# Transformer stack with modulated norms, several attention mixers and feed-forward blocks

A Trainium2 kernel in Tile, and a series of changes to it. Each change is traced through the code, then its result is given.

Weights are loaded in `unit` and split into a high and a low float32r part, and `mm3` sums three products per slab in one PSUM bank. In each mixer `attend` interleaves the score blocks of the next head pair, the value products of the current pair and a filler generator that supplies further projections; while `order(True)` is in force, `queue` chains every matmul to the one traced before it. Modulation values come from the generator `ada_steps(l)`, which `step` advances: 48 reductions fill `mod[l]`, then `self.A[2 * l]` and `self.A[2 * l + 1]` are written, then two groups of four reductions fill `self.bsh[2 * l]` and `self.bsh[2 * l + 1]`. A tile waits for a slot of its tag at its first write, and data dependences follow the order in which the code touches tiles, so a read that the code places before the write has nothing to wait for.

## The inputs

The reference program's inputs, by name, type and shape:

~~~text
x: float32 [1, 512, 1024]
p: float32 [1, 1, 512, 256]
ln_pre_mix: float32 [1, 1024]
w_in: float32 [1, 1024, 2560]
sgu_ln_g: float32 [1, 128]
sgu_ln_b: float32 [1, 128]
w_spatial: float32 [1, 4, 128, 128]
b_spatial: float32 [1, 4, 128]
attn_out_norm: float32 [1, 512]
sgu_out_norm: float32 [1, 512]
w_out: float32 [1, 1024, 1024]
ln_post_mix: float32 [1, 1024]
ln_pre_ffn: float32 [1, 1024]
w_gate_up: float32 [1, 1024, 5632]
w_down: float32 [1, 2816, 1024]
ln_post_ffn: float32 [1, 1024]
w_pe_gate: float32 [1, 1024, 1024]
b_pe_gate: float32 [1, 1024]
w_pe_proj: float32 [1, 256, 1024]
c_2: float32 [1, 1024]
ada_w_2: float32 [2, 1024, 6144]
ada_b_2: float32 [2, 6144]
norm_mix_2: float32 [2, 1024]
norm_ffn_2: float32 [2, 1024]
sb_w_in_2: float32 [1, 1024, 3072]
sb_w_out_2: float32 [1, 1024, 1024]
dsa_w_in_2: float32 [1, 1024, 2760]
dsa_q_norm_2: float32 [1, 128]
dsa_k_norm_2: float32 [1, 128]
dsa_w_uv_2: float32 [1, 16, 128, 64]
dsa_w_out_2: float32 [1, 1024, 1024]
rel_bias_2: float32 [32, 16]
ffn_w_up_2: float32 [2, 1024, 5632]
ffn_conv_w_2: float32 [2, 3, 5632]
ffn_conv_b_2: float32 [2, 5632]
ffn_w_down_2: float32 [2, 2816, 1024]
~~~

## The kernel

This version passes the check below. Parts that the changes do not touch are left out, as marked.

~~~python
import math
from contextlib import ExitStack
import concourse.bass as bass
import concourse.tile as tile
from concourse import mybir
F32 = mybir.dt.float32
F32R = mybir.dt.float32r
BF16 = mybir.dt.bfloat16
AF = mybir.ActivationFunctionType
ALU = mybir.AluOpType
PSUM = bass.MemoryType.PSUM
P = 128
S = 512
NB = S // P
D = 1024
KD = D // P
DFF = 2816
KF = DFF // P
EPS = 1e-6
NEG = -1e30
SENT = -3.0e38
TOPK = 128
AH, SBH, DH, IH = 8, 16, 16, 8
UNIT = 1024
BANKS = {"mm": 3, "sc": 2, "po": 1}
COLS = {}
# ... lines 27 to 36 left out
NCOLS = _n
def t5_buckets():
    out = []
    for n in range(S):
        if n < 16:
            out.append(n)
        else:
            v = 16 + int(math.log(n / 16) / math.log(128 / 16) * 16)
            out.append(min(v, 31))
    return out
class K:
    def __init__(self, tc, a, stop=99):
        self.tc, self.nc, self.a, self.stop = tc, tc.nc, a, stop
        self.n = 0
        self.turn = 0
        self.last = None
    def t(self, pool, shape, dt=F32, tag="t", bufs=None):
        self.n += 1
        return pool.tile(list(shape), dt, name=f"{tag}_{self.n}", tag=tag, bufs=bufs)
    def order(self, on):
        self.last = [] if on else None
    def queue(self, ins):
        if self.last is not None:
            for before in self.last:
                self.tc.add_manual_dep(ins.ins, before.ins.name,
                                       mybir.DependencyInfo(mybir.DependencyClass.NoSync, mybir.DependencyReason.DATA),
                                       reason="issue order")
            self.last = [ins]
    def matmul(self, *args, **kw):
        self.queue(self.nc.tensor.matmul(*args, **kw))
    def transpose(self, *args):
        self.queue(self.nc.tensor.transpose(*args))
    def unit(self, src, widths=(512, 512), eng=None):
        nc = self.nc
        n = sum(widths)
        raw = self.t(self.wp, [P, UNIT], F32, "raw", bufs=4)
        nc.sync.dma_start(raw[:, :n], src[:, :n])
        out, c = [], 0
        for w in widths:
            hi = self.t(self.wp, [P, 512], F32R, "whi", bufs=7)
            lo = self.t(self.wp, [P, 512], F32R, "wlo", bufs=7)
            nc.scalar.copy(hi[:, :w], raw[:, c:c + w])
            (eng or nc.vector).tensor_sub(lo[:, :w], raw[:, c:c + w], hi[:, :w].bitcast(F32))
            out.append((hi, lo))
            c += w
        return out
    def mm3(self, out, wh, wl, xh, xl, start, stop):
        mm = self.matmul
        mm(out, wl, xh, start=start, stop=False)
        mm(out, wh, xh, start=False, stop=False)
        mm(out, wh, xl, start=False, stop=stop)
    def units(self, srcs):
# ... lines 89 to 101 left out
        return out
    def slabs(self, pss, parts, xs, m=P, per=4, ks=None, n=None):
        for _ in self.slab_steps(pss, parts, xs, m, per, ks, n):
            pass
    def slab_steps(self, pss, parts, xs, m=P, per=4, ks=None, n=None):
        n = n or len(xs)
        pause = False
        for k in range(n) if ks is None else ks:
            xh, xl = xs[k]
            s = slice(k % per * m, k % per * m + m)
            for ps, w in zip(pss, parts):
                if pause:
                    yield
                pause = True
                hi, lo = w[k // per]
                self.mm3(ps, hi[:, s], lo[:, s], xh, xl, k == 0, k == n - 1)
    def tokmajor(self, pss, srcs, xs):
        for _ in self.tok_steps(pss, srcs, xs):
            pass
    def tok_steps(self, pss, srcs, xs):
        w = []
        for k in range(KD):
# ... lines 124 to 132 left out
    def bank(self, tag):
        return self.t(self.pp, [P, S], F32, tag, bufs=BANKS[tag])
    def any_ps(self):
        self.turn = (self.turn + 1) % 5
        return self.bank("sc" if self.turn > 2 else "mm")
    def mm_ps(self):
        return self.bank("mm")
    def sc_ps(self):
        return self.bank("sc")
    def tr_ps(self):
        return self.t(self.pp, [P, 2, S], F32, "tt", bufs=1)[:, 0, :]
    def four(self):
        return [self.bank("mm"), self.bank("mm"), self.bank("mm"), self.bank("po")]
    def add_square(self, acc, src, pool=None, tag="acc", eng=None):
        if acc is None:
            return self.square(src, self.t(pool or self.sp, [P, S], F32, tag, bufs=1))
        (eng or self.nc.gpsimd).tensor_add(acc, acc, self.square(src))
        return acc
    def square(self, src, out=None):
        sq = self.t(self.sp, [P, S], F32, "sq", bufs=2) if out is None else out
        self.nc.scalar.activation(sq, src, AF.Square)
        return sq
    def rsqrt(self, x, tag="rc", bufs=3, scale=1.0, pool=None):
        nc = self.nc
        n = x.shape[-1]
# ... lines 158 to 169 left out
        return z
    def stats(self, src, ones, out=None):
        rc = self.norm_cols(src, ones)
        return rc, self.norm_rows(rc, out)
    def norm_cols(self, src, ones):
        nc = self.nc
        pc = self.tr_ps()
        for tb in range(NB):
            self.matmul(pc[:, tb:tb + 1], src[:, tb * P:(tb + 1) * P], ones[:, 0:1], start=True, stop=True)
        ms = self.t(self.sp, [P, NB], F32, "ms", bufs=2)
        nc.vector.tensor_scalar(ms, pc[:, :NB], EPS, None, op0=ALU.add)
        rc = self.t(self.sp, [P, NB], F32, "rc", bufs=3)
        nc.gpsimd.tensor_tensor(rc, ms, self.mhalf[:, :NB], op=ALU.pow)
        return rc
    def norm_rows(self, rc, out=None):
        nc = self.nc
        pb = self.tr_ps()
        for tb in range(NB):
            self.matmul(pb[:, tb * P:(tb + 1) * P], rc[:, tb:tb + 1].to_broadcast([P, P]),
                             self.ident, start=True, stop=True)
        if out == "psum":
            return pb
        if out == "bc":
            R = self.t(self.cp, [P, D], F32, "bc", bufs=1)[:, :S]
        else:
            R = self.t(self.sp, [P, S], F32, "R", bufs=1) if out is None else out
        nc.vector.tensor_copy(R, pb)
        return R
    def split(self, src, i, kind="h", pool=None):
        pool = pool or self.xp
        hi = self.t(pool, [P, S], F32R, f"{kind}h{i}", bufs=1)
        lo = self.t(pool, [P, S], F32R, f"{kind}l{i}", bufs=1)
        self.nc.scalar.copy(hi, src)
        self.nc.vector.tensor_sub(lo, src, hi.bitcast(F32))
        return hi, lo
    def split_scaled(self, src, col, i, kind="h", pool=None):
        pool = pool or self.xp
        tags = (f"hl{2 * i}", f"hl{2 * i + 1}") if kind == "hl" else (f"{kind}h{i}", f"{kind}l{i}")
        hi, lo = (self.t(pool, [P, S], F32R, tag, bufs=1) for tag in tags)
        self.nc.scalar.activation(hi, src, AF.Copy, scale=col)
        self.nc.vector.scalar_tensor_tensor(lo, src, col, hi.bitcast(F32), op0=ALU.mult, op1=ALU.subtract)
        return hi, lo
    def col(self, name, i=0):
        c = COLS[name] + i
        return self.consts[:, c:c + 1]
    def build(self):
        tc, nc, a = self.tc, self.nc, self.a
        with ExitStack() as ctx:
            cp = ctx.enter_context(tc.tile_pool(name="const", bufs=1))
            self.wp = ctx.enter_context(tc.tile_pool(name="w", bufs=1))
            self.xp = ctx.enter_context(tc.tile_pool(name="x", bufs=1))
            self.sp = ctx.enter_context(tc.tile_pool(name="small", bufs=1))
            self.dp = ctx.enter_context(tc.tile_pool(name="dram", bufs=1, space=bass.MemoryType.DRAM))
            self.pp = ctx.enter_context(tc.tile_pool(name="banks", bufs=1, space=PSUM))
            self.cp = cp
            X = [self.t(self.xp, [P, S], F32, f"X{k}") for k in range(KD)]
# ... lines 226 to 245 left out
            self.c_row = self.dp.tile([1, D], F32, name="c_row", tag="c_row")
# ... lines 247 to 251 left out
            X, M, R = self.mixer_a(X)
# ... lines 253 to 270 left out
    def dump(self, X):
        for k in range(KD):
            self.nc.sync.dma_start(self.a["out"][:, k], X[k])
    def mixer_a(self, X):
        tc, nc, a = self.tc, self.nc, self.a
        xs = []
        def take(k):
            if k:
                nc.sync.dma_start(X[k], a["x"][:, k])
            xs.append(self.split_scaled(X[k], self.col("ln_pre_mix", k), k))
            return xs[k]
        with ExitStack() as ctx:
            mp = ctx.enter_context(tc.tile_pool(name="mixa", bufs=1))
            gctx = ctx.enter_context(ExitStack())
            pm2 = gctx.enter_context(tc.tile_pool(name="gate", bufs=1))
# ... lines 286 to 294 left out
            V = []
# ... lines 296 to 326 left out
            RB = self.t(pm2, [P, 4, P], F32, "RB")
# ... lines 328 to 353 left out
            at = ctx.enter_context(tc.tile_pool(name="atta", bufs=1))
# ... lines 355 to 357 left out
            def project(i, j):
                ps = self.mm_ps()
                yield from self.slab_steps([ps], [self.unit(w0[12 + 2 * i + j])], xs)
                if j == 0:
                    self.stack_q(qs[i % 2], ps, -0.125, R0)
                else:
                    ks[i] = self.stack_k(at, ps, R0)
            bias = {}
            def block(h, qb):
                if qb == 0:
                    bias[h] = self.t(at, [P, S], F32, "Bt", bufs=1)
                    nc.vector.scalar_tensor_tensor(bias[h], dist, 2.0 ** (-8.0 * (h + 1.0) / AH), base, op0=ALU.mult, op1=ALU.add)
                L = (qb + 1) * P
                ps = self.sc_ps()
                self.stacked(ps, qs[h // 2 % 2], ks[h // 2], h % 2, qb)
                sb = self.t(at, [P, S], F32, "sb", bufs=2)
                nm = self.t(at, [P, 1], F32, "nm", bufs=3)
                nc.vector.tensor_tensor_reduce(sb[:, :L], ps[:, :L], bias[h][:, S - L:], scale=1.0,
                                               scalar=3.0e38, op0=ALU.add, op1=ALU.min, accum_out=nm)
                return self.softmax(at, sb, nm, L, -1.0)
            def av(i, A):
                o, tr, mul = self.av(at, A, lambda kb, h: V[kb][:, (2 * i + h) * 64:(2 * i + h + 1) * 64], nc.scalar.copy)
                def end():
                    if i < 2:
                        ms[i] = self.split_scaled(o, self.col("attn_out_norm", i), i, "m", mp)
                    else:
                        ms[i] = self.split_scaled(o, self.col("attn_out_norm", i), i, "hl")
                    aacc[0] = self.add_square(aacc[0], o)
                return tr, mul, end
            M, macc = [], None
            def filler():
                for j in (1, 0):
                    yield from project(1, j)
                    yield
                rc = self.norm_cols(sacc, self.ones512)
                for i in (2, 3):
                    for j in (1, 0):
                        yield from project(i, j)
                        if i == 2 and j == 1:
                            Rs = self.norm_rows(rc, self.t(mp, [P, S], F32, "sacc", bufs=1))
                        yield
                for n in range(8):
                    ps = self.mm_ps()
                    yield from self.slab_steps([ps], [self.unit(a["w_out"][n][:, 512:], (512,))], ms[4:])
                    m = self.t(self.xp, [P, S], F32, f"hh{n}", bufs=1)
                    nc.vector.tensor_mul(m, ps, Rs)
                    M.append(m)
                    yield
            for j in (1, 0):
                for _ in project(0, j):
                    pass
            self.attend(AH // 2, block, av, filler(), (18, 16, 14, 12, 12), 8)
            aacc = aacc[0]
            pss = []
            for n in range(3):
                pss.append(self.mm_ps())
                self.slabs(pss[-1:], [self.unit(a["w_out"][n][:, :512], (512,))], ms[:4])
                if n == 0:
                    rc = self.norm_cols(aacc, self.ones512)
                if n == 1:
                    Ra = self.norm_rows(rc, self.t(mp, [P, S], F32, "sacc", bufs=1))
            for n in range(8):
                if n < 3:
                    ps = pss[n]
                else:
                    ps = self.mm_ps()
                    self.slabs([ps], [self.unit(a["w_out"][n][:, :512], (512,))], ms[:4])
                m = self.t(at, [P, S], F32, "sb", bufs=2)
                nc.vector.tensor_mul(m, ps, Ra)
                nc.vector.tensor_add(M[n], M[n], m)
                macc = self.add_square(macc, M[n], eng=nc.vector if n == 7 else None)
                if n:
                    nc.scalar.mul(M[n - 1], M[n - 1], self.col("ln_post_mix", n - 1))
            nc.scalar.mul(M[7], M[7], self.col("ln_post_mix", 7))
        _, R = self.stats(macc, self.ones1k, out="bc")
        return X, M, R
    def attend(self, pairs, block, av, filler, budget, ahead=0):
        A = None
        self.order(True)
        for _ in range(ahead):
            next(filler, None)
        for i in range(-1, pairs):
            nxt, n = [[], []], budget[i + 1]
            if i >= 0:
                tr, mul, end = av(i, A)
            for s in range(8):
                if i + 1 < pairs:
                    nxt[s // NB].append(block(2 * i + 2 + s // NB, s % NB))
                if i >= 0 and s % 2:
                    tr(s // 2)
                    if s > 1:
                        mul(s // 2 - 1)
                for _ in range((s + 1) * n // 8 - s * n // 8):
                    next(filler, None)
            if i >= 0:
                mul(NB - 1)
                end()
            A = nxt
        for _ in filler:
            pass
        self.order(False)
    def stack_q(self, out, src, scale, R=None):
        nc = self.nc
        if R is not None:
            f = self.t(self.sp, [P, S], F32, "sq", bufs=2)
            nc.vector.scalar_tensor_tensor(f, src, scale, R, op0=ALU.mult, op1=ALU.mult)
            src, scale = f, 1.0
        for h in range(2):
            hs, other = slice(h * 64, h * 64 + 64), slice(64 - h * 64, 128 - h * 64)
            nc.scalar.activation(out[hs, h, :], src[hs], AF.Copy, scale=scale)
            nc.vector.scalar_tensor_tensor(out[other, h, :], src[hs], scale, out[hs, h, :].bitcast(F32),
                                           op0=ALU.mult, op1=ALU.subtract)
    def stack_k(self, pool, src, R=None):
        nc = self.nc
        k = self.t(pool, [P, 2, 2, S], F32R, "k", bufs=2)
        if R is not None:
            f = self.t(self.sp, [P, S], F32, "sq", bufs=2)
            nc.vector.tensor_mul(f, src, R)
            src = f
        for h in range(2):
            hs, other = slice(h * 64, h * 64 + 64), slice(64 - h * 64, 128 - h * 64)
            nc.scalar.copy(k[hs, h, 0, :], src[hs])
            nc.vector.tensor_sub(k[hs, h, 1, :], src[hs], k[hs, h, 0, :].bitcast(F32))
            nc.sync.dma_start(k[other, h].bitcast(F32), k[hs, h].bitcast(F32))
        return k
    def stacked(self, ps, q, k, h, qb, stop=True):
        n = max((qb + 1) * P, 256)
        for j in (1, 0):
            self.matmul(ps[:, :n], q[:, h, qb * P:(qb + 1) * P], k[:, h % k.shape[1], j, :n], start=j == 1, stop=stop and j == 0)
    def post(self, X, M, R, k):
        self.nc.vector.tensor_mul(M[k], M[k], R)
        self.nc.vector.tensor_add(X[k], X[k], M[k])
# ... lines 490 to 513 left out
    def softmax(self, pool, sb, nm, L, sign):
        nc = self.nc
        e = self.t(pool, [P, L], F32, f"A{L}", bufs=4)
        den = self.t(pool, [P, 1], F32, "den", bufs=3)
        nc.scalar.activation(e, sb[:, :L], AF.Exp, bias=nm, scale=sign, accum_out=den)
        rd = self.t(pool, [P, 1], F32, "rd", bufs=2)
        nc.vector.reciprocal(rd, den)
        nc.vector.tensor_scalar(e, e, rd, None, op0=ALU.mult)
        return e
    def av(self, pool, A, V, copy):
        nc = self.nc
        out, at = self.bank("po"), {}
        def tr(kb):
            n = S - kb * P
            pt = self.t(self.pp, [P, 2, S], F32, "tt", bufs=1)
            for h in range(2):
                for qb in range(kb, NB):
                    self.transpose(pt[:, h, (qb - kb) * P:(qb - kb + 1) * P], A[h][qb][:, kb * P:(kb + 1) * P], self.ident)
            at[kb] = self.t(pool, [P, 2, S], F32, "AT", bufs=2)
            if copy is None:
                nc.vector.tensor_copy(at[kb][:, 0, :n], pt[:, 0, :n])
                nc.scalar.copy(at[kb][:, 1, :n], pt[:, 1, :n])
            else:
                copy(at[kb][:, :, :n], pt[:, :, :n])
        def mul(kb):
            for h in range(2):
                self.matmul(out[h * 64:h * 64 + 64, kb * P:], V(kb, h), at[kb][:, h, :S - kb * P], start=kb == 0, stop=kb == NB - 1)
        return out, tr, mul
    def ffn_a(self, X, M, R):
        tc, nc, a = self.tc, self.nc, self.a
        acc, xs = None, []
        with tc.tile_pool(name="ffn", bufs=1) as fp:
# ... lines 546 to 553 left out
            _, R = self.stats(acc, self.ones1k)
# ... lines 555 to 587 left out
            _, R = self.stats(macc, self.ones1k, out="psum")
            E = []
# ... lines 590 to 608 left out
            for n in range(8):
                if n == 0:
                    self.slabs(ps, w, xs)
                elif n > 3:
                    ps = [self.mm_ps()]
                    self.slabs(ps, [self.unit(a["w_pe_gate"][n])], xs)
                g = self.t(fp, [P, S], F32, "g", bufs=2)
                nc.scalar.activation(g, ps.pop(0), AF.Sigmoid, bias=self.col("b_pe_gate", n))
                nc.vector.tensor_mul(g, g, E[n])
                nc.vector.tensor_add(X[n], X[n], g)
                self.finish(X, n, 0)
                self.step()
    def down(self, src, hs):
        ps = self.any_ps()
        w = self.unit(src[:, :1024]) + self.unit(src[:, 1024:2048]) + self.unit(src[:, 2048:], (512, 256))
        self.slabs([ps], [w], hs)
        return ps
    def broadcast_row(self, src):
        cb = self.t(self.cp, [P, D], F32, "bc", bufs=1)
        self.nc.sync.dma_start(cb, src)
        return cb
    def step(self, n=1):
        for _ in range(n):
            next(self.ada, None)
    def dots(self, jobs):
        nc, raw = self.nc, None
        for i, (src, row, out) in enumerate(jobs):
            raw = self.t(self.wp, [P, D], F32, "ada", bufs=1)
            nc.sync.dma_start(raw, src)
            yield
            nc.vector.tensor_tensor_reduce(raw, raw, row, scale=1.0, scalar=0.0, op0=ALU.mult, op1=ALU.add, accum_out=out)
    def ada_steps(self, l):
        nc, a = self.nc, self.a
        cb = self.broadcast_row(bass.AP(tensor=self.c_row.tensor, offset=self.c_row.offset, ap=[[0, P], [1, D]]))
        mod = self.mod[l]
        yield from self.dots([(a["ada_w"][l, f], cb, mod[:, f:f + 1]) for f in range(48)])
        c = COLS[f"ada_b{l}"]
        nc.vector.tensor_add(mod, mod, self.consts[:, c:c + 48])
        for j, norm in enumerate(("norm_mix", "norm_ffn")):
            c = COLS[f"{norm}{l}"]
            nc.vector.scalar_tensor_tensor(self.A[2 * l + j], mod[:, 24 * j + 8:24 * j + 16], 1.0, self.consts[:, c:c + KD],
                                           op0=ALU.add, op1=ALU.mult)
        pt = self.tr_ps()
        self.transpose(pt[:48, :P], mod, self.ident)
        rows = self.t(self.sp, [P, S], F32, "sq", bufs=2)[:48, :P]
        nc.scalar.copy(rows, pt[:48, :P])
        flat = self.dp.tile([48, P], F32, name=f"mods{l}", tag=f"mods{l}")
        nc.sync.dma_start(flat, rows)
        for j in range(2):
            b = 2 * l + j
            sh = self.broadcast_row(bass.AP(tensor=flat.tensor, offset=flat.offset + 24 * j * P, ap=[[0, P], [1, D]]))
            yield from self.dots([(a["w_first"][b, i], sh, self.bsh[b][:, i:i + 1]) for i in range(4)])
    def begin(self):
        self.acc, self.xd = None, []
    def finish(self, X, n, b):
        self.xd.append(self.split_scaled(X[n], self.A[b][:, n:n + 1], n))
        self.acc = self.add_square(self.acc, X[n])
    def residual(self, X, n, ps, l, gate, b):
        self.nc.vector.scalar_tensor_tensor(X[n], ps, self.mod[l][:, gate * 8 + n:gate * 8 + n + 1], X[n],
                                            op0=ALU.mult, op1=ALU.add)
        if b < 4:
            self.finish(X, n, b)
        else:
            self.nc.sync.dma_start(self.a["out"][:, n], X[n])
    def enter(self, X, b, ws):
        nc = self.nc
        pss = [self.bank("mm"), self.bank("mm"), self.bank("sc"), self.bank("po")]
        w = self.units(ws)
        self.slabs(pss, w, self.xd, ks=range(0, 2))
        rc = self.norm_cols(self.acc, self.ones1k)
        self.slabs(pss, w, self.xd, ks=range(2, 4))
        R = self.norm_rows(rc)
        self.slabs(pss, w, self.xd, ks=range(4, KD))
        def slab(i, out=None, raw=False):
            u = self.t(self.sp, [P, S], F32, "sq", bufs=2) if out is None else out
            nc.vector.tensor_mul(u, pss[i], R)
            if raw:
                return u, self.bsh[b][:, i:i + 1]
            nc.scalar.activation(u, u, AF.Identity, bias=self.bsh[b][:, i:i + 1])
            return u
        mod, sh = self.mod[b // 2], 24 * (b % 2)
        def operand(pool, tag):
            xs = []
            for k in range(KD):
                hi = self.t(self.xp, [P, S], F32R, f"hh{k}", bufs=1)
                lo = self.t(self.xp, [P, S], F32R, f"hl{k}", bufs=1)
                f = self.t(pool, [P, S], F32, tag(k), bufs=1)
                (nc.gpsimd if k % 4 else nc.vector).tensor_mul(f, X[k], R)
                nc.vector.tensor_scalar(f, f, self.A[b][:, k:k + 1], mod[:, sh + k:sh + k + 1], op0=ALU.mult, op1=ALU.add)
                nc.scalar.copy(hi, f)
                nc.vector.tensor_sub(lo, f, hi.bitcast(F32))
                xs.append((hi, lo))
            return xs
        return slab, operand
    def project(self, X, src, ms, l, gate, b):
        state = {}
        def start(k):
            if not state:
                state.update(ps=[self.mm_ps() for _ in range(3)], w=self.units([src[i] for i in range(3)]), k=0)
            for j in range(state["k"], k):
                yield from self.slab_steps(state["ps"], state["w"], ms, ks=[j], n=KD)
                yield
            state["k"] = k
        def fourth(k):
            state["ps"].append(self.sc_ps())
            state["w"].append(self.unit(src[3]))
            yield from self.slab_steps(state["ps"][3:], state["w"][3:], ms, ks=range(k), n=KD)
            yield
        def rest():
            self.begin()
            ps, w = state["ps"], state["w"]
            self.slabs(ps, w, ms, ks=range(state["k"], KD))
            for n in range(KD):
                if not ps:
                    ps = [self.mm_ps()]
                    self.slabs(ps, [self.unit(src[n])], ms)
                self.residual(X, n, ps.pop(0), l, gate, b)
                self.step()
        return start, fourth, rest
    def mixer_sb(self, X):
        tc, nc, a = self.tc, self.nc, self.a
        with tc.tile_pool(name="sb", bufs=1) as mp:
            w = a["sb_w_in"]
            slab, operand = self.enter(X, 0, [w[8 + i] for i in range(4)])
            identb = self.t(mp, [P, P], BF16, "identb")
            nc.vector.tensor_copy(identb, self.ident)
            dmask = self.t(mp, [P, S], F32, "keep", bufs=2)[:, :P]
# ... lines 736 to 741 left out
            V = [self.t(mp, [P, 1024], F32, f"v{tb}") for tb in range(NB)]
            qs, ks = [self.t(mp, [P, 2, S], F32R, f"qs{b}") for b in range(2)], {}
            def take(i, j, src):
                if j == 0:
                    self.stack_q(qs[i % 2], src, 0.125)
                else:
                    ks[i] = self.stack_k(mp, src)
            xs = operand(mp, lambda k: f"mh{k}" if k < 6 else f"ml{k - 6}")
            for i in range(2):
                for j in range(2):
                    take(i, j, slab(2 * i + j))
            def values(half, pv):
                yield from self.tok_steps(pv, [w[4 * half + i] for i in range(4)], xs)
                for tb in range(NB):
                    nc.scalar.copy(V[tb][:, half * 512:(half + 1) * 512], pv[tb])
            ms = []
            def block(h, qb):
                L = (qb + 1) * P
                ps = self.sc_ps()
                self.stacked(ps, qs[h // 2 % 2], ks[h // 2], h % 2, qb, False)
                self.matmul(ps[:, L - P:L], identb, dmaskb, start=False, stop=True)
                keep = self.t(mp, [P, S], F32, "keep", bufs=2)
                nc.scalar.activation(keep[:, :L], ps[:, :L], AF.Sigmoid, scale=-1.0)
                beta = self.t(mp, [P, L], F32, f"A{L}", bufs=4)
                nc.scalar.activation(beta, ps[:, :L], AF.Sigmoid)
                nc.vector.tensor_tensor_scan(keep[:, :L][:, ::-1], keep[:, :L][:, ::-1], zero.to_broadcast([P, L]), 1.0,
                                             op0=ALU.mult, op1=ALU.add)
                nc.gpsimd.tensor_mul(beta[:, :L - 1], beta[:, :L - 1], keep[:, 1:L])
                return beta
            def av(i, A):
                o, tr, mul = self.av(mp, A, lambda kb, h: V[kb][:, (2 * i + h) * 64:(2 * i + h + 1) * 64], None if i == 7 else nc.vector.tensor_copy)
                def end():
                    if i < 6:
                        ms.append(self.split(o, i, "m", mp))
                        return
                    m = self.t(mp, [P, 2, 2, S], F32R, "k", bufs=2)
                    nc.scalar.copy(m[:, 0, 0, :], o)
                    nc.vector.tensor_sub(m[:, 0, 1, :], o, m[:, 0, 0, :].bitcast(F32))
                    ms.append((m[:, 0, 0, :], m[:, 0, 1, :]))
                return tr, mul, end
            def filler():
                tt = self.t(self.pp, [P, 2, S], F32, "tt", bufs=1)
                yield from values(1, [tt[:, 0, :], tt[:, 1, :], self.bank("po"), self.mm_ps()])
                yield
                for i in range(2, 8):
                    for j in (1, 0):
                        pq = self.mm_ps()
                        yield from self.slab_steps([pq], [self.unit(w[8 + 2 * i + j])], xs)
                        take(i, j, pq)
                        yield
                yield from start(KD - 1)
                yield from fourth(KD - 1)
            for _ in values(0, [self.mm_ps(), self.mm_ps(), self.mm_ps(), self.sc_ps()]):
                pass
            start, fourth, rest = self.project(X, a["sb_w_out"], ms, 0, 2, 1)
            self.attend(SBH // 2, block, av, filler(), (38, 16, 16, 16, 16, 16, 10, 12, 16))
            self.step(100)
            self.ada = self.ada_steps(1)
            rest()
    def ffn_conv(self, X, l):
        tc, nc, a = self.tc, self.nc, self.a
        with tc.tile_pool(name="ffn", bufs=1) as fp:
            w = a["ffn_w_up"][l]
            cc = self.t(fp, [P, 4, 44], F32, "conv")
            nc.sync.dma_start(cc, a["conv"][l])
            slab, operand = self.enter(X, 2 * l + 1, [w[i] for i in range(4)])
            xs = operand(fp, lambda k: f"Hh{14 + k}")
            hs = []
            for n in range(KF):
                ys = []
                for j in range(2):
                    if n < 2:
                        ps = slab(2 * n + j)
                    else:
                        ps = self.any_ps()
                        self.slabs([ps], [self.unit(w[2 * n + j])], xs)
                        self.step()
                    f = j * KF + n
                    y = self.t(fp, [P, S], F32, "gu"[j], bufs=2)
                    tap = [cc[:, t, f:f + 1] for t in range(3)]
                    nc.scalar.activation(y, ps, AF.Identity, bias=cc[:, 3, f:f + 1], scale=tap[2])
                    for d in (1, 2):
                        nc.vector.scalar_tensor_tensor(y[:, d:], ps[:, :S - d], tap[2 - d], y[:, d:], op0=ALU.mult, op1=ALU.add)
                    ys.append(y)
                g, u = ys
                nc.scalar.activation(g, g, AF.Silu)
                nc.gpsimd.tensor_mul(g, g, u)
                hs.append(self.split(g, n, "H", fp))
            self.begin()
            for n in range(8):
                ps = self.down(a["ffn_w_down"][l, n], hs)
                self.step()
                self.residual(X, n, ps, l, 5, 2 * l + 2)
    def mixer_dsa(self, X):
        tc, nc, a = self.tc, self.nc, self.a
        with ExitStack() as ctx:
            Tw = self.Tw
            mp = ctx.enter_context(tc.tile_pool(name="dsa", bufs=1))
            w = a["dsa_w_in"]
            slab, operand = self.enter(X, 2, [w[i] for i in range(4)])
            xs = operand(mp, lambda k: f"q{8 + k}")
            lat = slab(0, self.t(mp, [P, S], F32, "q13"))
            def index_query(i, u, bias):
                q = self.t(mp, [P, 2, S], F32R, f"v{i}")
                for h in range(2):
                    hs, other = slice(h * 64, h * 64 + 64), slice(64 - h * 64, 128 - h * 64)
                    nc.scalar.activation(q[hs, h, :], u[hs], AF.Identity, bias=bias[hs])
                    nc.vector.scalar_tensor_tensor(q[other, h, :], u[hs], bias[hs], q[hs, h, :].bitcast(F32),
                                                   op0=ALU.add, op1=ALU.subtract)
                return q
            qi = [index_query(i, *slab(1 + i, raw=True)) for i in range(3)]
            pq = self.mm_ps()
            self.slabs([pq], [self.unit(w[4])], xs)
            q = self.t(mp, [P, 2, S], F32R, "v3")
            self.stack_q(q, pq, 1.0)
# ... lines 857 to 875 left out
            for qb in range(1, NB):
                L = (qb + 1) * P
                isc = self.t(mp, [P, L], F32, f"isc{qb}")
                for h in range(IH):
# ... lines 880 to 883 left out
                    if h == 0:
                        nc.vector.tensor_scalar(isc[:, :L], r[:, :L], wi[:, qb, 0:1], None, op0=ALU.mult)
                    else:
                        nc.vector.scalar_tensor_tensor(isc[:, :L], r[:, :L], wi[:, qb, h:h + 1], isc[:, :L],
                                                       op0=ALU.mult, op1=ALU.add)
                nc.gpsimd.affine_select(isc[:, L - P:L], isc[:, L - P:L], pattern=[[-1, P]], compare_op=ALU.is_ge,
                                        fill=NEG, base=0, channel_multiplier=1)
                work[qb] = isc
            def rounds(n):
                for _ in range(n):
                    for qb in range(1, NB):
                        L = (qb + 1) * P
                        m8 = self.t(mp, [P, 8], F32, "m8", bufs=8)
                        nc.vector.max(m8, work[qb][:, :L])
                        nc.vector.match_replace(work[qb][:, :L], m8, work[qb][:, :L], SENT)
            ones32 = self.t(mp, [P, 32], F32, "ones32")
            nc.vector.memset(ones32, 1.0 / DH / 8)
            Q, rq = [], []
            def query(h, n):
                pq = self.mm_ps()
                yield from self.slab_steps([pq], [self.unit(w[6 + h], eng=nc.gpsimd)], xs)
                q = self.t(mp, [P, S], F32, f"q{h}")
                nc.scalar.copy(q, pq)
                Q.append(q)
                rounds(n)
            def norms(h):
                rows = self.t(self.sp, [P, S], F32, "R", bufs=1)
                for j in range(4):
                    sq = self.square(Q[h - 3 + j])
                    yield
                    pn, js = self.sc_ps(), slice(j * 32, (j + 1) * 32)
                    self.matmul(pn[js], ones32, sq, start=True, stop=True)
                    nc.scalar.copy(rows[js], pn[js])
                yield
                yield
                pt = self.sc_ps()
                for qb in range(NB):
                    self.transpose(pt[:, qb * P:(qb + 1) * P], rows[:, qb * P:(qb + 1) * P], self.ident)
                ms_ = self.t(mp, [P, NB, 4], F32, "qms", bufs=2)
                nc.vector.tensor_scalar(ms_, pt.rearrange("p (b j r) -> p b j r", b=NB, j=4)[:, :, :, 0], EPS, None, op0=ALU.add)
                r_ = self.rsqrt(ms_.rearrange("p b j -> p (b j)"), f"rq{h // 4}", 1, 128.0 ** -0.5, mp)
                rq.append(r_.rearrange("p (b j) -> p b j", b=NB))
            for h in range(4):
                for _ in query(h, 2):
                    pass
            for _ in norms(3):
                pass
            Rk = self.t(mp, [P, S], F32, "bm", bufs=2)
            self.stats(self.square(lat), self.ones128, out=Rk)
            gg = self.t(mp, [P, 1], F32, "gg")
            nc.vector.tensor_mul(gg, self.col("dsa_q_norm"), self.col("dsa_k_norm"))
            kn = self.t(mp, [P, S], F32, "kn")
            nc.vector.scalar_tensor_tensor(kn, lat, gg, Rk, op0=ALU.mult, op1=ALU.mult)
            lh = self.t(mp, [P, S], F32R, "q14")
            ll = self.t(mp, [P, S], F32R, "q15")
            nc.scalar.copy(lh, lat)
            nc.vector.tensor_sub(ll, lat, lh.bitcast(F32))
            wu = self.unit(a["dsa_w_uv"])
            V = [self.t(mp, [P, 1024], F32, f"v{tb}") for tb in range(NB)]
            for half in range(2):
                for tb in range(NB):
                    ts = slice(tb * P, (tb + 1) * P)
                    ps = self.mm_ps()
                    self.mm3(ps, lh[:, ts], ll[:, ts], wu[half][0], wu[half][1], True, True)
                    nc.scalar.copy(V[tb][:, half * 512:(half + 1) * 512], ps)
            for h in range(4, 8):
                for _ in query(h, 2):
                    pass
            for _ in norms(7):
                pass
            pick = [None] * NB
            for qb in range(NB):
                L = (qb + 1) * P
                if qb == 0:
                    pk_ = self.t(mp, [P, L], F32, "pick0")
                    nc.vector.memset(pk_, 0.0)
                else:
                    pk_ = work[qb]
                    nc.vector.tensor_scalar(pk_[:, :L], work[qb][:, :L], SENT, NEG, op0=ALU.not_equal, op1=ALU.mult)
                nc.gpsimd.affine_select(pk_[:, L - P:L], pk_[:, L - P:L], pattern=[[-1, P]], compare_op=ALU.is_ge,
                                        fill=NEG, base=0, channel_multiplier=1)
                pick[qb] = pk_
            ms = []
            Ts = {}
            def block(h, qb):
                if qb == 0:
                    Ts[h] = self.t(mp, [P, S], F32, "Th", bufs=2)
                    nc.sync.dma_start(Ts[h], bass.AP(tensor=Tw.tensor, offset=Tw.offset + h * 1024, ap=[[1, P], [1, S]]))
                L = (qb + 1) * P
                ps = self.sc_ps()
                self.matmul(ps[:, :L], Q[h][:, qb * P:(qb + 1) * P], kn[:, :L], start=True, stop=True)
                bm = self.t(mp, [P, S], F32, "bm", bufs=2)
                nc.gpsimd.tensor_add(bm[:, :L], Ts[h][:, :L][:, ::-1], pick[qb][:, :L])
                sb = self.t(mp, [P, S], F32, "sb", bufs=2)
                nc.vector.scalar_tensor_tensor(sb[:, :L], ps[:, :L], rq[h // 4][:, qb, h % 4:h % 4 + 1], bm[:, :L],
                                               op0=ALU.mult, op1=ALU.add)
                nm = self.t(mp, [P, 1], F32, "nm", bufs=4)
                nc.vector.tensor_reduce(nm, sb[:, :L], axis=mybir.AxisListType.X, op=ALU.max, negate=True)
                return self.softmax(mp, sb, nm, L, 1.0)
            def av(i, A):
                o, tr, mul = self.av(mp, A, lambda kb, h: V[kb][:, (2 * i + h) * 64:(2 * i + h + 1) * 64], nc.scalar.copy)
                def end():
                    hi = self.t(mp, [P, S], F32R, f"q{2 * i}")
                    lo = self.t(mp, [P, S], F32R, f"q{2 * i + 1}")
                    nc.scalar.copy(hi, o)
                    nc.vector.tensor_sub(lo, o, hi.bitcast(F32))
                    ms.append((hi, lo))
                return tr, mul, end
            def filler():
                norm = iter(())
                for h in range(8, 16):
                    for _ in query(h, 0):
                        yield
                        next(norm, None)
                    yield
                    if h in (11, 15):
                        norm = norms(h)
                for _ in start(KD - 1):
                    yield
                    next(norm, None)
                yield from fourth(KD - 1)
            start, fourth, rest = self.project(X, a["dsa_w_out"], ms, 1, 2, 3)
            self.attend(DH // 2, block, av, filler(), (14, 12, 12, 10, 12, 12, 5, 5, 12))
            rest()
    def rel_bias(self, pool):
        nc, a = self.nc, self.a
        rb = self.t(self.cp, [DH, 32], F32, "rb")
        nc.gpsimd.dma_start(rb, a["rel_bias"])
        row = self.t(pool, [P, 2, S], F32, "AT", bufs=2).rearrange("p a b -> p (a b)")[:DH]
        b = t5_buckets()
        runs = []
        for x in range(1024):
            v = b[min(max(x - P + 1, 0), S - 1)]
            if runs and runs[-1][0] == v:
                runs[-1][2] = x + 1
            else:
                runs.append([v, x, x + 1])
        for v, x0, x1 in runs:
            nc.gpsimd.tensor_copy(row[:, x0:x1], rb[:, v:v + 1].to_broadcast([DH, x1 - x0]))
        self.Tw = self.dp.tile([DH, 1024], F32, name="Tw", tag="Tw")
        nc.gpsimd.dma_start(self.Tw, row)
def lay_out(i):
    import numpy as np
    def c(x):
        return np.ascontiguousarray(x)
    def fm(w):
        k, n = w.shape
        return c(w.reshape(k // P, P, n // P, P).transpose(2, 1, 0, 3).reshape(n // P, P, k))
    def tm(w):
        m = w.shape[1] // 512
        return c(w.reshape(4, 2, P, m, 512).transpose(3, 0, 2, 1, 4).reshape(4 * m, P, 1024))
    def pairs(a, b):
        return c(np.stack([fm(a), fm(b)], 1).reshape(-1, P, a.shape[0]))
    def cols(v):
        return v.reshape(-1, P).T
# ... lines 1039 to 1085 left out
def kernel(_stop=99, **inputs):
# ... lines 1087 to 1091 left out
    for name, v in lay_out(inputs).items():
        arrays[f"in_{name}"] = v
        args[name] = nc.dram_tensor(f"in_{name}", v.shape, mybir.dt.from_np(v.dtype), kind="ExternalInput").ap()
    args["out"] = nc.dram_tensor("out_x", (P, KD, S), F32, kind="ExternalOutput").ap()
# ... lines 1096 to 1101 left out
~~~

## The check

Each version is built for the chip and then run in the instruction-level simulator with its race detector on. The run must end, and the outputs must be finite and agree with the reference within bounds. A version can fail by a data race (a PSUM bank conflict among them), a semaphore race, a deadlock, NaN or inf, wrong values, a read of memory that it has not written, or a refusal by the build. The simulator fills memory that was never written with NaN and refuses most reads of bytes that still belong to an earlier tile. Tile gives a tile its slot at its first write; tiles of one tag take their slots in the order in which the code first writes them, while other ready work may be reordered; a deadlock over slots is found when the kernel is built.

## Change 1, to the kernel above

~~~diff
--- before.py
+++ after.py
@@ -907,16 +907,16 @@
                 Q.append(q)
                 rounds(n)
             def norms(h):
-                rows = self.t(self.sp, [P, S], F32, "R", bufs=1)
+                pn = self.mm_ps()
                 for j in range(4):
                     sq = self.square(Q[h - 3 + j])
                     yield
-                    pn, js = self.sc_ps(), slice(j * 32, (j + 1) * 32)
-                    self.matmul(pn[js], ones32, sq, start=True, stop=True)
-                    nc.scalar.copy(rows[js], pn[js])
+                    self.matmul(pn[j * 32:(j + 1) * 32, :], ones32, sq, start=True, stop=True)
+                rows = self.t(mp, [P, S], F32, "bm", bufs=2)
+                nc.scalar.copy(rows, pn)
                 yield
                 yield
-                pt = self.sc_ps()
+                pt = self.mm_ps()
                 for qb in range(NB):
                     self.transpose(pt[:, qb * P:(qb + 1) * P], rows[:, qb * P:(qb + 1) * P], self.ident)
                 ms_ = self.t(mp, [P, NB, 4], F32, "qms", bufs=2)
~~~

The change makes `norms` gather its four row sums in one "mm" bank held across yields, copy them once into a "bm" tile, and transpose into another "mm" bank. Two things are to be checked: whether `pn` and `pt` can get "mm" slots beside the three that `start` holds under the forced matmul order, and whether `rows` shares the two "bm" slots with `block` without a cycle.

In the filler, `norms(15)` is created just before `start(KD - 1)` and is resumed after each of its yields. First `start` writes `ps[0]`. On the next turn `norms` only squares and `start` writes `ps[1]`. On the third, `norms` issues its first matmul into `pn`, and `start` then reaches its first matmul into `ps[2]`. Tag "mm" has three slots, now held by `ps[0]`, `ps[1]` and `pn`.

`ps[0]` and `ps[1]` stay open until `rest`. `pn` is released by `nc.scalar.copy(rows, pn)`, which needs the matmuls for `j` = 1, 2, 3. `queue` chains each of those behind the matmul into `ps[2]`. That matmul waits for a slot, the slot waits for `pn`, and `pn` waits for matmuls behind it: the circle is closed. `pt` would want a further bank beside `start`'s three, but it is traced only on the seventh resumption of `norms`.

On "bm", `rows` and one `block` tile, which is consumed inside its own call, fit the two slots. The deadlock lies in "mm".

Verdict: it deadlocks.

Result: the version deadlocked.

~~~text
DeadlockException: Deadlock detected!
Tile raw_3448_14016 (needed by I-14017, InstDMACopy from kernel.py::73) is waiting for a slot of tag 'raw' of pool 'w' (bufs=4); all of that tag's slots are held by raw_3395_13778, raw_3421_13887, raw_3430_13930, raw_3439_13973.
Tile Th_3287_13491 (needed by I-13492, InstDMACopy from kernel.py::971) is waiting for a slot of tag 'Th' of pool 'dsa' (bufs=2); all of that tag's slots are held by Th_3209_13272, Th_3254_13405.
Tile whi_3398_13784 (needed by I-13786, InstTensorCopy from kernel.py::78) is waiting for a slot of tag 'whi' of pool 'w' (bufs=7); all of that tag's slots are held by whi_3195_13239, whi_3197_13243, whi_3199_13247, whi_3201_13251, whi_3203_13255, whi_3205_13259, whi_3396_13780.
[cut]
~~~

## Change 2, to the kernel above

~~~diff
--- before.py
+++ after.py
@@ -636,7 +636,8 @@
             raw = self.t(self.wp, [P, D], F32, "ada", bufs=1)
             nc.sync.dma_start(raw, src)
             yield
-            nc.vector.tensor_tensor_reduce(raw, raw, row, scale=1.0, scalar=0.0, op0=ALU.mult, op1=ALU.add, accum_out=out)
+            self.tc.keep_in_program_order(
+                nc.vector.tensor_tensor_reduce(raw, raw, row, scale=1.0, scalar=0.0, op0=ALU.mult, op1=ALU.add, accum_out=out))
     def ada_steps(self, l):
         nc, a = self.nc, self.a
         cb = self.broadcast_row(bass.AP(tensor=self.c_row.tensor, offset=self.c_row.offset, ap=[[0, P], [1, D]]))
~~~

The change passes the `tensor_tensor_reduce` instruction in `dots` to `self.tc.keep_in_program_order` and leaves its operands as they were. Two things are to be checked: whether the fixed order leaves no cycle with the single "ada" slot and the other tiles Vector work waits for, and whether each reduction still reads `raw` and `row` only after their loads.

On resuming, `dots` runs the reduction of a job before it asks for the next `raw`. In traced order one "ada" tile is therefore live at a time, and its successor waits for a reduction traced earlier. The kept order adds order edges in that same direction, a later instruction behind an earlier one. A circle needs some earlier Vector instruction that waits for a later reduction.

The rows do not supply one: `cb` and then the two `sh` tiles take the single "bc" slot in turn, each after the last instruction that reads its predecessor. `pt` is read by one copy and `rows` by one DMA, both before the next yield. `ada_steps(1)` begins after `self.step(100)` has drained the first generator. No printed line gives the circle its backward edge.

`nc.sync.dma_start(raw, src)` and the load in `broadcast_row` stand before the reduction that reads them, and its operands are unchanged. Both read-after-write dependences are still recorded, so the reduction waits until both loads have completed.

Verdict: it passes the check.

Result: the version passed the check.

## Change 3, to the kernel above

~~~diff
--- before.py
+++ after.py
@@ -723,7 +723,6 @@
                     ps = [self.mm_ps()]
                     self.slabs(ps, [self.unit(src[n])], ms)
                 self.residual(X, n, ps.pop(0), l, gate, b)
-                self.step()
         return start, fourth, rest
     def mixer_sb(self, X):
         tc, nc, a = self.tc, self.nc, self.a
@@ -815,7 +814,7 @@
                     else:
                         ps = self.any_ps()
                         self.slabs([ps], [self.unit(w[2 * n + j])], xs)
-                        self.step()
+                        self.step(0 if n < 5 else 1 + j)
                     f = j * KF + n
                     y = self.t(fp, [P, S], F32, "gu"[j], bufs=2)
                     tap = [cc[:, t, f:f + 1] for t in range(3)]
@@ -830,7 +829,7 @@
             self.begin()
             for n in range(8):
                 ps = self.down(a["ffn_w_down"][l, n], hs)
-                self.step()
+                self.step(2)
                 self.residual(X, n, ps, l, 5, 2 * l + 2)
     def mixer_dsa(self, X):
         tc, nc, a = self.tc, self.nc, self.a
~~~

The change removes the `step` call from `rest`, skips steps for `n < 5` in the `ffn_conv` up loop, takes more per later pass, and takes two per down pass. Two things are to be checked: whether `ada_steps(1)` has written `self.A[2]` before the first `residual` of `ffn_conv(X, 0)`, and whether `self.bsh[3]` is complete before `ffn_conv(X, 1)` reads it.

`self.ada = self.ada_steps(1)` still stands in `mixer_sb` after `self.step(100)`, and `rest` no longer advances it, so the generator enters `ffn_conv(X, 0)` with no step taken. `dots` yields before each of its 48 reductions, which puts the writes of `self.A[2]` and `self.A[3]` on step 49. In the up loop `n` from 2 to 4 takes none, and each of the 17 values from 5 to 21 takes 1 + 2. After `n = 20` the count is 48, `n = 21` brings it to 51, and the first down pass makes it 53 before `residual`. `self.A[2]` is written before `finish` reads it.

After step 49 come two groups of four jobs. The last reduction into `self.bsh[2]` runs on step 53 and the last into `self.bsh[3]` on step 57. The eight down passes take 16, for 67 in all, so both are complete inside `ffn_conv(X, 0)`. `rest` in `mixer_dsa` needs no step, and later steps meet an exhausted generator, where `next(self.ada, None)` does nothing.

Verdict: it passes the check.

Result: the version passed the check.

## Change 4, on top of change 2

~~~diff
--- before.py
+++ after.py
@@ -649,6 +649,8 @@
             c = COLS[f"{norm}{l}"]
             nc.vector.scalar_tensor_tensor(self.A[2 * l + j], mod[:, 24 * j + 8:24 * j + 16], 1.0, self.consts[:, c:c + KD],
                                            op0=ALU.add, op1=ALU.mult)
+        for _ in range(3):
+            yield
         pt = self.tr_ps()
         self.transpose(pt[:48, :P], mod, self.ident)
         rows = self.t(self.sp, [P, S], F32, "sq", bufs=2)[:48, :P]
@@ -724,7 +726,6 @@
                     ps = [self.mm_ps()]
                     self.slabs(ps, [self.unit(src[n])], ms)
                 self.residual(X, n, ps.pop(0), l, gate, b)
-                self.step()
         return start, fourth, rest
     def mixer_sb(self, X):
         tc, nc, a = self.tc, self.nc, self.a
@@ -796,8 +797,6 @@
                 pass
             start, fourth, rest = self.project(X, a["sb_w_out"], ms, 0, 2, 1)
             self.attend(SBH // 2, block, av, filler(), (38, 16, 16, 16, 16, 16, 10, 12, 16))
-            self.step(100)
-            self.ada = self.ada_steps(1)
             rest()
     def ffn_conv(self, X, l):
         tc, nc, a = self.tc, self.nc, self.a
@@ -807,6 +806,8 @@
             nc.sync.dma_start(cc, a["conv"][l])
             slab, operand = self.enter(X, 2 * l + 1, [w[i] for i in range(4)])
             xs = operand(fp, lambda k: f"Hh{14 + k}")
+            if l == 0:
+                self.ada = self.ada_steps(1)
             hs = []
             for n in range(KF):
                 ys = []
@@ -824,6 +825,8 @@
                     for d in (1, 2):
                         nc.vector.scalar_tensor_tensor(y[:, d:], ps[:, :S - d], tap[2 - d], y[:, d:], op0=ALU.mult, op1=ALU.add)
                     ys.append(y)
+                    if n >= KF // 2 and j == 0:
+                        self.step()
                 g, u = ys
                 nc.scalar.activation(g, g, AF.Silu)
                 nc.gpsimd.tensor_mul(g, g, u)
@@ -947,8 +950,8 @@
                     ps = self.mm_ps()
                     self.mm3(ps, lh[:, ts], ll[:, ts], wu[half][0], wu[half][1], True, True)
                     nc.scalar.copy(V[tb][:, half * 512:(half + 1) * 512], ps)
-            for h in range(4, 8):
-                for _ in query(h, 2):
+            for h in range(4, 9):
+                for _ in query(h, 2 if h < 8 else 0):
                     pass
             for _ in norms(7):
                 pass
@@ -992,7 +995,7 @@
                 return tr, mul, end
             def filler():
                 norm = iter(())
-                for h in range(8, 16):
+                for h in range(9, 16):
                     for _ in query(h, 0):
                         yield
                         next(norm, None)
@@ -1004,7 +1007,7 @@
                     next(norm, None)
                 yield from fourth(KD - 1)
             start, fourth, rest = self.project(X, a["dsa_w_out"], ms, 1, 2, 3)
-            self.attend(DH // 2, block, av, filler(), (14, 12, 12, 10, 12, 12, 5, 5, 12))
+            self.attend(DH // 2, block, av, filler(), (10, 10, 10, 11, 11, 12, 5, 5, 12))
             rest()
     def rel_bias(self, pool):
         nc, a = self.nc, self.a
~~~

The change adds three yields to `ada_steps`, starts `ada_steps(1)` in `ffn_conv`, redistributes `step` calls, and moves `query(8, 0)` ahead of `attend` with new budgets. Two things are to be checked: whether `ada_steps(1)` runs its last reduction into `self.bsh[3]` before `ffn_conv(X, 1)` reads that column, and whether `rq[h // 4]` is appended before each `block(h, qb)` uses it.

With three bare yields after the writes of `self.A`, the steps of `ada_steps(1)` fall as follows: 49 writes `self.A[2]`, 52 starts the first group of four jobs, 56 completes `self.bsh[2]`, and 60 runs the fourth reduction into `self.bsh[3]`. The generator starts in `ffn_conv(X, 0)`. The up loop gives 40 steps, and `n >= KF // 2 and j == 0` adds 11, for 51. Eight down passes with one step each make 59. `rest` no longer steps, so the printed code takes none in `mixer_dsa`.

In `ffn_conv(X, 1)`, `slab(3)` for `n = 1`, `j = 1` reads `self.bsh[3][:, 3:4]`. No step precedes it there, since the loop steps only from `n = 2`. The column's only reduction is step 60, one short, so the activation reads bytes never written.

In the other place `Q[8]` is ready early, `rq[2]` is appended on filler call 32 and `block(8, 0)` follows call 41; `rq[3]` comes on call 64 and `block(12, 0)` follows that call. That place holds, but the missing step remains.

Verdict: it reads memory that it has not written, or goes out of bounds.

Result: the version read memory that it had not written, or went out of bounds.

~~~text
RuntimeError: Attempt to read data for sbuf tensor bsh3_26_112 (id: 31) accessed memory that's uninitialized
~~~

## Change 5, on top of change 3

This one passes the check and is taken as given; a later change starts from it.

~~~diff
--- before.py
+++ after.py
@@ -636,7 +636,8 @@
             raw = self.t(self.wp, [P, D], F32, "ada", bufs=1)
             nc.sync.dma_start(raw, src)
             yield
-            nc.vector.tensor_tensor_reduce(raw, raw, row, scale=1.0, scalar=0.0, op0=ALU.mult, op1=ALU.add, accum_out=out)
+            self.tc.keep_in_program_order(
+                nc.vector.tensor_tensor_reduce(raw, raw, row, scale=1.0, scalar=0.0, op0=ALU.mult, op1=ALU.add, accum_out=out))
     def ada_steps(self, l):
         nc, a = self.nc, self.a
         cb = self.broadcast_row(bass.AP(tensor=self.c_row.tensor, offset=self.c_row.offset, ap=[[0, P], [1, D]]))
@@ -648,6 +649,8 @@
             c = COLS[f"{norm}{l}"]
             nc.vector.scalar_tensor_tensor(self.A[2 * l + j], mod[:, 24 * j + 8:24 * j + 16], 1.0, self.consts[:, c:c + KD],
                                            op0=ALU.add, op1=ALU.mult)
+        for _ in range(3):
+            yield
         pt = self.tr_ps()
         self.transpose(pt[:48, :P], mod, self.ident)
         rows = self.t(self.sp, [P, S], F32, "sq", bufs=2)[:48, :P]
@@ -794,8 +797,6 @@
                 pass
             start, fourth, rest = self.project(X, a["sb_w_out"], ms, 0, 2, 1)
             self.attend(SBH // 2, block, av, filler(), (38, 16, 16, 16, 16, 16, 10, 12, 16))
-            self.step(100)
-            self.ada = self.ada_steps(1)
             rest()
     def ffn_conv(self, X, l):
         tc, nc, a = self.tc, self.nc, self.a
@@ -805,6 +806,8 @@
             nc.sync.dma_start(cc, a["conv"][l])
             slab, operand = self.enter(X, 2 * l + 1, [w[i] for i in range(4)])
             xs = operand(fp, lambda k: f"Hh{14 + k}")
+            if l == 0:
+                self.ada = self.ada_steps(1)
             hs = []
             for n in range(KF):
                 ys = []
~~~

## Change 6, to the kernel above

~~~diff
--- before.py
+++ after.py
@@ -388,21 +388,18 @@
             def filler():
                 for j in (1, 0):
                     yield from project(1, j)
-                    yield
                 rc = self.norm_cols(sacc, self.ones512)
                 for i in (2, 3):
                     for j in (1, 0):
                         yield from project(i, j)
                         if i == 2 and j == 1:
                             Rs = self.norm_rows(rc, self.t(mp, [P, S], F32, "sacc", bufs=1))
-                        yield
                 for n in range(8):
                     ps = self.mm_ps()
                     yield from self.slab_steps([ps], [self.unit(a["w_out"][n][:, 512:], (512,))], ms[4:])
                     m = self.t(self.xp, [P, S], F32, f"hh{n}", bufs=1)
                     nc.vector.tensor_mul(m, ps, Rs)
                     M.append(m)
-                    yield
             for j in (1, 0):
                 for _ in project(0, j):
                     pass
~~~

The change removes three bare yields from the `mixer_a` filler, so each `next` may finish one product and begin the following one. Two things are to be checked: whether `stack_k` for a later pair can wait for a "k" slot that earlier-pair `block` calls still read without a cycle, and whether `qs[i % 2]` is rewritten only after every `block` of its previous pair.

`slab_steps` on one bank yields 7 times over the eight slabs of `xs`, so without the bare yields a projection ends on every seventh call of `next`, starting with call 8. `stack_k` for pairs 1, 2 and 3 runs on calls 8, 22 and 36, and `stack_q` on calls 15, 29 and 43. "k" has two slots. Call 22 falls between `block(1, 2)` and `block(1, 3)`, so `ks[2]` must wait for the slot of `ks[0]`; call 36 likewise precedes three blocks that read `ks[1]`.

Neither wait closes a circle. The blocks still to come need their own `qs`, `ks` and "sc" bank, and the matmuls chained before them are project chunks, those of `norm_rows` on call 22, `tr` and `mul`, none of which reads the waiting tile. The product's bank is already copied into `f`, one of two "sq" slots. The blocks run and release the slot.

`qs[0]` is rewritten on call 29, after pair 0's last block, which follows call 23. `qs[1]` is rewritten on call 43, after pair 1's last block, which follows call 40. Pairs 1, 2 and 3 start after calls 26, 42 and 56, with their operands ready.

Verdict: it passes the check.

Result: the version passed the check.

## Change 7, on top of change 2

~~~diff
--- before.py
+++ after.py
@@ -724,7 +724,6 @@
                     ps = [self.mm_ps()]
                     self.slabs(ps, [self.unit(src[n])], ms)
                 self.residual(X, n, ps.pop(0), l, gate, b)
-                self.step()
         return start, fourth, rest
     def mixer_sb(self, X):
         tc, nc, a = self.tc, self.nc, self.a
@@ -807,6 +806,8 @@
             nc.sync.dma_start(cc, a["conv"][l])
             slab, operand = self.enter(X, 2 * l + 1, [w[i] for i in range(4)])
             xs = operand(fp, lambda k: f"Hh{14 + k}")
+            if l == 0:
+                self.ada = self.ada_steps(1)
             hs = []
             for n in range(KF):
                 ys = []
@@ -816,7 +817,7 @@
                     else:
                         ps = self.any_ps()
                         self.slabs([ps], [self.unit(w[2 * n + j])], xs)
-                        self.step()
+                        self.step(1 + j * (n % 2))
                     f = j * KF + n
                     y = self.t(fp, [P, S], F32, "gu"[j], bufs=2)
                     tap = [cc[:, t, f:f + 1] for t in range(3)]
~~~

The change removes the `step` call from `rest`, replaces `self.ada` with a fresh `ada_steps(1)` in `ffn_conv`, and takes an extra up-loop step on odd `n`. Two things are to be checked: whether `self.A[2]` is written before the first `residual` of `ffn_conv(X, 0)` reads it, and whether all of `self.bsh[3]` is written before `ffn_conv(X, 1)` reads it.

`mixer_sb` still runs `self.step(100)` and creates `ada_steps(1)`, but `rest` takes no step, so that generator is never entered. `ffn_conv(X, 0)` replaces it by a fresh one, and no work is lost or done twice. The 48 jobs of the first `dots` put the write of `self.A[2]` on step 49. In the up loop each of the 20 values of `n` from 2 takes two steps, and the ten odd ones from 3 to 21 take a third when `j` is 1: 50 steps. The first down pass makes 51 before `residual`, so `finish` reads a written `self.A[2]`.

Eight jobs follow the first 48, so `self.bsh[2]` is complete on step 53 and the last reduction into `self.bsh[3]` is step 57. The down passes add 8 to the 50, for 58. Both rows are whole before `mixer_dsa` enters, and therefore before `slab(3)` of `ffn_conv(X, 1)`. The test `l == 0` keeps the second call from making another generator, and its steps meet an exhausted one.

Verdict: it passes the check.

Result: the version passed the check.

## Change 8, on top of change 5

~~~diff
--- before.py
+++ after.py
@@ -649,8 +649,6 @@
             c = COLS[f"{norm}{l}"]
             nc.vector.scalar_tensor_tensor(self.A[2 * l + j], mod[:, 24 * j + 8:24 * j + 16], 1.0, self.consts[:, c:c + KD],
                                            op0=ALU.add, op1=ALU.mult)
-        for _ in range(3):
-            yield
         pt = self.tr_ps()
         self.transpose(pt[:48, :P], mod, self.ident)
         rows = self.t(self.sp, [P, S], F32, "sq", bufs=2)[:48, :P]
@@ -817,7 +815,7 @@
                     else:
                         ps = self.any_ps()
                         self.slabs([ps], [self.unit(w[2 * n + j])], xs)
-                        self.step(0 if n < 5 else 1 + j)
+                        self.step()
                     f = j * KF + n
                     y = self.t(fp, [P, S], F32, "gu"[j], bufs=2)
                     tap = [cc[:, t, f:f + 1] for t in range(3)]
@@ -825,6 +823,8 @@
                     for d in (1, 2):
                         nc.vector.scalar_tensor_tensor(y[:, d:], ps[:, :S - d], tap[2 - d], y[:, d:], op0=ALU.mult, op1=ALU.add)
                     ys.append(y)
+                    if n >= KF // 2 and j == 0:
+                        self.step()
                 g, u = ys
                 nc.scalar.activation(g, g, AF.Silu)
                 nc.gpsimd.tensor_mul(g, g, u)
@@ -948,8 +948,8 @@
                     ps = self.mm_ps()
                     self.mm3(ps, lh[:, ts], ll[:, ts], wu[half][0], wu[half][1], True, True)
                     nc.scalar.copy(V[tb][:, half * 512:(half + 1) * 512], ps)
-            for h in range(4, 8):
-                for _ in query(h, 2):
+            for h in range(4, 9):
+                for _ in query(h, 2 if h < 8 else 0):
                     pass
             for _ in norms(7):
                 pass
@@ -993,7 +993,7 @@
                 return tr, mul, end
             def filler():
                 norm = iter(())
-                for h in range(8, 16):
+                for h in range(9, 16):
                     for _ in query(h, 0):
                         yield
                         next(norm, None)
@@ -1005,7 +1005,7 @@
                     next(norm, None)
                 yield from fourth(KD - 1)
             start, fourth, rest = self.project(X, a["dsa_w_out"], ms, 1, 2, 3)
-            self.attend(DH // 2, block, av, filler(), (14, 12, 12, 10, 12, 12, 5, 5, 12))
+            self.attend(DH // 2, block, av, filler(), (10, 10, 10, 11, 11, 12, 5, 5, 12))
             rest()
     def rel_bias(self, pool):
         nc, a = self.nc, self.a
~~~

The change removes three yields from `ada_steps`, redistributes up-loop steps in `ffn_conv`, and moves `query(8, 0)` ahead of `attend` with a smaller total budget. Two things are to be checked: whether `ada_steps(1)` writes `self.A[2]` and `self.bsh[3]` before their first readers, and whether the filler appends `Q[h]` and `rq[h // 4]` before each `block(h, qb)` reads them.

Without the bare yields `ada_steps` writes its two `self.A` tiles on step 49, completes its first `bsh` row on step 53 and its second on step 57. In `ffn_conv(X, 0)` the up loop takes 40 steps, plus 11 for `n` from 11 to 21: 51, already past 49. Down passes of two add 16, for 67, so `self.A[2]` and `self.bsh[3]` precede their readers. `ada_steps(0)` gets the same steps as in the version it starts from and needs three fewer.

The filler now begins at `h = 9`. A query takes eight calls, so `Q[h]` is appended on call 8 × (`h` − 8), and `Q[15]` on call 56. `norms(11)` is created on call 25, and its seventh resumption, on call 32, appends `rq[2]`. `norms(15)` is created on call 57 and appends `rq[3]` on call 64.

`block(8, 0)` follows 10 + 10 + 10 + 11 = 41 calls. `block(12, 0)` follows 41 + 11 + 12 = 64, just after `rq[3]`. `block(14, 0)` follows 69. `start` uses `ms[6]` from call 75, and `end` appends it after call 74.

Verdict: it passes the check.

Result: the version passed the check.

## Change 9, to the kernel above

~~~diff
--- before.py
+++ after.py
@@ -648,6 +648,8 @@
             c = COLS[f"{norm}{l}"]
             nc.vector.scalar_tensor_tensor(self.A[2 * l + j], mod[:, 24 * j + 8:24 * j + 16], 1.0, self.consts[:, c:c + KD],
                                            op0=ALU.add, op1=ALU.mult)
+        for _ in range(3):
+            yield
         pt = self.tr_ps()
         self.transpose(pt[:48, :P], mod, self.ident)
         rows = self.t(self.sp, [P, S], F32, "sq", bufs=2)[:48, :P]
@@ -830,7 +832,7 @@
             self.begin()
             for n in range(8):
                 ps = self.down(a["ffn_w_down"][l, n], hs)
-                self.step()
+                self.step(2)
                 self.residual(X, n, ps, l, 5, 2 * l + 2)
     def mixer_dsa(self, X):
         tc, nc, a = self.tc, self.nc, self.a
~~~

The change adds three bare yields to `ada_steps` before its transpose and takes two steps instead of one per down pass of `ffn_conv`. Two things are to be checked: whether `ada_steps(0)` still fills `self.bsh[0]` before `mixer_sb` reads it, and whether `ada_steps(1)` writes `self.A[2]` and `self.bsh[3]` before their first readers.

`finish(X, 0, 0)` in the last loop of `ffn_a` reads `self.A[0]`, whose printed writer is `ada_steps(0)` on its 49th step. The kernel it changes passes, so 49 steps precede that read, and the loop's eight `self.step()` calls make at least 57. The new yields come after the `self.A` writes, so step 49 is unmoved; they shift the completion of `self.bsh[0]` from step 53 to 56 and of `self.bsh[1]` from 57 to 60. With 57 taken, `self.bsh[0]` is full before `mixer_sb` calls `slab`. `self.step(100)` runs whatever is left for `self.bsh[1]` before `ffn_conv(X, 0)`.

`ada_steps(1)` is created before `rest`, which takes 8 steps. The up loop of `ffn_conv(X, 0)` takes 40, for 48, and the first `self.step(2)` makes 50, so `self.A[2]` is written on step 49, before the first `residual`. Eight down passes give 16, for 64 in all. That passes 56, where `self.bsh[2]` is complete, and 60, where `self.bsh[3]` is, so `mixer_dsa` and `ffn_conv(X, 1)` both read written rows.

Verdict: it passes the check.

Result: the version passed the check.

## Change 10, to the kernel above

~~~diff
--- before.py
+++ after.py
@@ -406,22 +406,13 @@
             for j in (1, 0):
                 for _ in project(0, j):
                     pass
-            self.attend(AH // 2, block, av, filler(), (18, 16, 14, 12, 12), 8)
+            self.attend(AH // 2, block, av, filler(), (16, 18, 18, 14, 14))
             aacc = aacc[0]
-            pss = []
-            for n in range(3):
-                pss.append(self.mm_ps())
-                self.slabs(pss[-1:], [self.unit(a["w_out"][n][:, :512], (512,))], ms[:4])
-                if n == 0:
-                    rc = self.norm_cols(aacc, self.ones512)
-                if n == 1:
-                    Ra = self.norm_rows(rc, self.t(mp, [P, S], F32, "sacc", bufs=1))
+            Ra = self.t(mp, [P, S], F32, "sacc", bufs=1)
+            self.stats(aacc, self.ones512, out=Ra)
             for n in range(8):
-                if n < 3:
-                    ps = pss[n]
-                else:
-                    ps = self.mm_ps()
-                    self.slabs([ps], [self.unit(a["w_out"][n][:, :512], (512,))], ms[:4])
+                ps = self.mm_ps()
+                self.slabs([ps], [self.unit(a["w_out"][n][:, :512], (512,))], ms[:4])
                 m = self.t(at, [P, S], F32, "sb", bufs=2)
                 nc.vector.tensor_mul(m, ps, Ra)
                 nc.vector.tensor_add(M[n], M[n], m)
@@ -431,11 +422,9 @@
             nc.scalar.mul(M[7], M[7], self.col("ln_post_mix", 7))
         _, R = self.stats(macc, self.ones1k, out="bc")
         return X, M, R
-    def attend(self, pairs, block, av, filler, budget, ahead=0):
+    def attend(self, pairs, block, av, filler, budget):
         A = None
         self.order(True)
-        for _ in range(ahead):
-            next(filler, None)
         for i in range(-1, pairs):
             nxt, n = [[], []], budget[i + 1]
             if i >= 0:
@@ -443,14 +432,14 @@
             for s in range(8):
                 if i + 1 < pairs:
                     nxt[s // NB].append(block(2 * i + 2 + s // NB, s % NB))
-                if i >= 0 and s % 2:
-                    tr(s // 2)
-                    if s > 1:
-                        mul(s // 2 - 1)
-                for _ in range((s + 1) * n // 8 - s * n // 8):
+                steps = (s + 1) * n // 8 - s * n // 8
+                for _ in range(steps // 2):
+                    next(filler, None)
+                if i >= 0:
+                    (mul if s % 2 else tr)(s // 2)
+                for _ in range(steps - steps // 2):
                     next(filler, None)
             if i >= 0:
-                mul(NB - 1)
                 end()
             A = nxt
         for _ in filler:
~~~

The change drops `ahead` from `attend`, alternates `tr` and `mul` between halves of the filler steps, sets new `mixer_a` budgets, and simplifies its output loop. Two things are to be checked: whether the `mixer_a` filler has produced `qs` and `ks` before each pair's first `block`, and whether the earlier `tr(0)` follows every filler use of "tt" and "po" in all three callers.

In `mixer_a` a projection takes seven yields and the bare one, so the six projections of the filler end on calls 8, 16, 24, 32, 40 and 48. Pair 1's first block follows 16 calls, pair 2's follows 34 and pair 3's follows 52, so `ks` and `qs` are ready. `qs[0]` is rewritten on call 32 and `qs[1]` on call 48, after the blocks of pairs 0 and 1, which end by calls 16 and 34.

There the filler takes no "po", and "tt" serves `norm_cols`, `norm_rows` and `tr`, each read out where it is written. `mixer_dsa`'s printed filler takes only "mm" and "sc".

In `mixer_sb` the filler holds "tt" and "po" through `values(1, ...)`. `block(4, 0)` reads pair 2's `qs[0]` and `ks[2]` after 38 + 16 = 54 calls, in the kernel it changes as here, and pair 2's projections take 16, so `values` ends by call 38. `tr(0)` now follows call 39. `mul` still runs 0 to 3 before `end`, and `Ra` takes "sacc" after the drained filler's last read of `Rs`.

Verdict: it passes the check.

Result: the version passed the check.
